# A change to a kernel

A Trainium2 kernel in raw Bass for eight cores. Each change is traced through the code before it is run; then its result is given, and at the end why.

## The inputs

From the reference program:

~~~python
D_MODEL = 1024
BATCH = 8
SEQ = 2048
DEPTH = 2
CHUNK = 64
Q_BLOCK = 128
N_A = DEPTH // 2
N_B = DEPTH - N_A
CONV_W = 3
N_HEADS = 8
QK_NOPE = 128
QK_ROPE = 64
V_HEAD = 128
Q_LORA = 384
KV_LORA = 256
D_FF = 2816
ROPE_THETA = 10000.0
EPS = 1e-6
NEG_INF = -1e30
MAX_POS_OFFSET = 8192
kernel_name = 'yoco_shortconv_mla_convffn'
def setup_inputs(seed: int = 0) -> dict:
    key = jax.random.key(seed)
    ks = jax.random.split(key, 32)
    f32 = jnp.float32
    resid = (2 * DEPTH) ** -0.5
    def w(k, shape, fan_in, extra=1.0):
        return jax.random.normal(k, shape, f32) * (fan_in ** -0.5) * extra
    def gain(k, shape):
        return 1.0 + 0.02 * jax.random.normal(k, shape, f32)
    x = jax.random.normal(ks[0], (BATCH, SEQ, D_MODEL), f32)
    offsets = jax.random.randint(ks[1], (BATCH, 1), 0, MAX_POS_OFFSET, dtype=jnp.int32)
    positions = offsets + jnp.arange(SEQ, dtype=jnp.int32)[None, :]
    return {
        'x': x,
        'positions': positions,
        'attn_norm': gain(ks[2], (DEPTH, D_MODEL)),
        'ffn_norm': gain(ks[3], (DEPTH, D_MODEL)),
        'final_norm': gain(ks[4], (D_MODEL,)),
        'sc_w_in': w(ks[5], (N_A, D_MODEL, 3 * D_MODEL), D_MODEL),
        'sc_conv_w': w(ks[6], (N_A, CONV_W, D_MODEL), CONV_W),
        'sc_w_out': w(ks[7], (N_A, D_MODEL, D_MODEL), D_MODEL, resid),
        'kv_in_norm': gain(ks[8], (D_MODEL,)),
        'w_dkv': w(ks[9], (D_MODEL, KV_LORA), D_MODEL),
        'kv_latent_norm': gain(ks[10], (KV_LORA,)),
        'w_kr': w(ks[11], (D_MODEL, QK_ROPE), D_MODEL),
        'w_uk': w(ks[12], (KV_LORA, N_HEADS * QK_NOPE), KV_LORA),
        'w_uv': w(ks[13], (KV_LORA, N_HEADS * V_HEAD), KV_LORA),
        'w_dq': w(ks[14], (N_B, D_MODEL, Q_LORA), D_MODEL),
        'q_latent_norm': gain(ks[15], (N_B, Q_LORA)),
        'w_uq': w(ks[16], (N_B, Q_LORA, N_HEADS * (QK_NOPE + QK_ROPE)), Q_LORA),
        'w_o': w(ks[17], (N_B, N_HEADS * V_HEAD, D_MODEL), N_HEADS * V_HEAD, resid),
        'ffn_w_up': w(ks[18], (DEPTH, D_MODEL, 2 * D_FF), D_MODEL),
        'ffn_conv_w': w(ks[19], (DEPTH, CONV_W, D_FF), CONV_W),
        'ffn_conv_b': 0.02 * jax.random.normal(ks[20], (DEPTH, D_FF), f32),
        'ffn_w_down': w(ks[21], (DEPTH, D_FF, D_MODEL), D_FF, resid),
    }
~~~

## The kernel

This version passes the check below. Parts that the changes do not touch are left out, as marked.

~~~python
import contextlib
import math
import numpy as np
import concourse.bass as bass
import concourse.mybir as mybir
from concourse.bass_utils import run_bass_kernel_spmd
F32 = mybir.dt.float32
BF16 = mybir.dt.bfloat16
I32 = mybir.dt.int32
ALU = mybir.AluOpType
AF = mybir.ActivationFunctionType
S = 2048
D = 1024
NTT = 4
TT = 512
DFF = 2816
NHC = 22
GRP = 4
NHEAD = 8
EPS = 1e-6
SCALE = 192.0 ** -0.5
TWO_PI = 2.0 * math.pi
PI_LIM = 3.1415925
K = 1024
VW = 130
HSLOT = 12 * K + 16 * VW * 2
C_ATTN = 0
C_FFN = 16
C_FINAL = 32
C_KVIN = 40
C_KVLAT = 48
C_QLAT = 50
# ... lines 33 to 35 left out
C_INVF = 256
C_SIGN = 257
C_BIAS = 258
C_NCOL = 264
GROUPS = [(g0, min(g0 + GRP, NHC)) for g0 in range(0, NHC, GRP)]
# ... lines 41 to 46 left out
        self.after = {}
    def up(self, event, by=1):
        self.value += by
        assert event not in self.after, event
        self.after[event] = self.value
        return self.sem, by
    def at(self, event):
        return self.sem, (0 if self.known is None else self.known[event])
# ... lines 55 to 58 left out
    def wait_ge(self, sem, value):
        if value > self.seen.get(sem.name, 0):
            self.q.wait_ge(sem, value)
            self.seen[sem.name] = value
class Banks:
    def __init__(self):
        self.bank = {}
        self.before = {}
# ... lines 67 to 76 left out
    def take(self, name, product):
        r = self.rings[name]
        b = r[0][r[1] % len(r[0])]
        r[1] += 1
# ... lines 81 to 94 stand in the diff
    for name, ids in (("mb", range(6)), ("nb", (6, 7)), ("s", (0, 1, 2)), ("o", (3, 4, 5)), ("m7", (6, 7))):
        bk.ring(name, ids)
    ring = {"main": "mb"}
    def put(*some):
        for st in some:
            kind = st[0]
            if kind == "sqm":
                if st[2] == 0:
                    bk.take("mb" if st[1][0] in ("lq", "lk") else "nb", ("norm", st[1]))
            elif kind in ("unit", "oc", "up", "down", "lat", "kr", "krj"):
                bk.take("mb", st)
            elif kind in ("qx", "qn", "kn", "qp", "vh"):
                bk.take(ring["main"], st)
            elif kind == "score":
                bk.take("s", st)
            elif kind == "pv" and st[3] == 0:
                bk.take("o", ("o",) + st[1:3] + (0,))
                bk.take("o", ("o",) + st[1:3] + (1,))
            steps.append(st)
    def fill(lists, i):
# ... lines 115 to 150 stand in the diff
            unit(j, tt, f[j])
    for j in range(4):
# ... lines 153 to 158 stand in the diff
            unit(j, tt)
        if j + 2 < 8:
            put(("win", j + 2))
# ... lines 162 to 168 stand in the diff
        def up(j, tt, downs=()):
            put(("up", l, j, tt, 0))
            if opening:
                put(*opening.pop(0))
            put(("up", l, j, tt, 1))
            if opening:
                put(*opening.pop(0))
            put(("taps", l, j, tt))
            while lag:
                put(lag.pop(0))
            silu, gate = ("silu", l, j, tt), ("gate", l, j, tt)
            if downs:
                put(silu, *downs)
                put(gate)
            else:
                lag.extend((silu, gate))
            for _ in range(2):
                if fillers:
                    put(fillers.pop(0))
        put(("dn", l, 0), ("dn", l, 1))
        for gi in range(LASTG + 1):
# ... lines 190 to 195 stand in the diff
            per = len(todo) // ((g1 - g0) * NTT)
            order = [(j, tt) for j in range(g0, g1) for tt in range(NTT)]
            if gi == 0:
# ... lines 199 to 208 left out
            if 0 < gi < LASTG:
                put(("dn", l, gi + 1))
        put(*fillers)
        put(*lag)
# ... lines 213 to 219 stand in the diff
            fill(beside, i)
        put(("kr", tt), ("table", tt))
        fill(beside, 5)
        q, k = ("lq", tt), ("lk", tt)
        return [[("sq", q, 0, 2)], [("sq", q, 2, 1), ("sqm", q, 0, 2), ("krj", tt)],
                [("sq", k, 0, 2), ("sqm", q, 2, 1)], [("fin", q), ("sqm", k, 0, 2)],
# ... lines 226 to 237 stand in the diff
        pair, out = (hd + 1) // 2, []
        for tt in range(NTT):
            some = [(kind, hd, tt) for kind in ("qn", "kn", "vh")]
            if pair < NHEAD // 2 and tt // 2 == (hd + 1) % 2:
                some = [("qx", pair, tt)] + some[:2] + [("qp", pair, tt)] + some[2:]
# ... lines 243 to 251 left out
        return [(kind, 0, tt) for kind in ("qx", "qn", "kn", "qp", "vh")]
    put(("blank", 0))
    for i, p in enumerate([(kind, 0, 0) for kind in ("qx", "qn", "kn", "vh")]):
# ... lines 255 to 261 stand in the diff
            first.setdefault(i, []).append(p)
    first[28] = [("wa", "uq", 2), ("wa", "qr", 2)]
    blocks = [(hd, qt, kb) for hd in range(NHEAD) for qt in range(NTT) for kb in range(4 * qt + 4)]
# ... lines 265 to 269 left out
    for i, (hd, qt, kb) in enumerate(blocks):
# ... lines 271 to 287 left out
        if kb == 4 * qt + 1:
            put(("even", hd, qt, 0))
        elif kb == 4 * qt + 3:
            put(("even", hd, qt, 1))
# ... lines 292 to 316 stand in the diff
    steps, bk = plan()
    def dram(name, shape, dt, kind="ExternalInput"):
        return nc.dram_tensor(name, shape, dt, kind=kind).ap()
    xT_d = dram("xT", [NTT, 128, 8 * TT], F32)
# ... lines 321 to 328 left out
    wkr_d = dram("w_kr", [128, 8 * 128], F32)
    wuk_d = dram("w_uk", [128, 2 * 1024], F32)
    wuv_d = dram("w_uv", [128, 2 * 1024], F32)
    wdq_d = dram("w_dq", [128, 8 * 384], F32)
# ... lines 333 to 338 stand in the diff
            def __init__(self, name, nbytes):
                h = stack.enter_context(nc.sbuf_tensor("sb_" + name, [128, nbytes // 2], BF16))
                self.view = {BF16: h[:, :], F32: h[:, :].bitcast(F32), I32: h[:, :].bitcast(I32)}
            def at(self, off, n, dt=BF16, p0=0, p1=128):
                sz = 2 if dt == BF16 else 4
                return self.view[dt][p0:p1, off // sz: off // sz + n]
        hbuf = Mem("h", 64 * K)
        A = Mem("A", 32 * K)
        B = Mem("B", 2 * HSLOT + 2 * VW)
        W1 = Mem("W1", 4 * K)
        W2 = Mem("W2", 12 * K)
        W3 = Mem("W3", 12 * K)
        W4 = Mem("W4", 16 * K)
        Dg = Mem("Dg", 512 + 8 * K)
        E = Mem("E", 18 * K)
        cst = Mem("cst", 4 * C_NCOL)
        cb = Mem("cb", 1024)
# ... lines 356 to 361 stand in the diff
            signals[name] = sig
            return sig
        signals = {}
        pe_done = signal("pe_done")
        act_done = signal("act_done")
        dve_done = signal("dve_done")
        pool_done = signal("pool_done")
        cst_in, cb_in, pos_in = signal("cst_in"), signal("cb_in"), signal("pos_in")
        x_in = [signal("x0_in_%d" % i) for i in range(4)] + [signal("x%d_in" % t) for t in range(1, NTT)]
        win_in = [signal("win_in_%d" % i) for i in range(4)]
# ... lines 372 to 377 left out
        wqr_in = [signal("wqr_in_%d" % i) for i in range(2)]
        sin_moved = [signal("sin_moved_%d" % t) for t in range(NTT)]
        cos_moved = [signal("cos_moved_%d" % t) for t in range(NTT)]
        kr_moved = signal("kr_moved")
# ... lines 382 to 387 stand in the diff
        ones = cb.at(0, 128)
        Jm = cb.at(256, 128)
        ident = cb.at(512, 128)
        swap = cb.at(768, 128)
        def bank(product, lo=0, hi=TT, p0=0, p1=128):
            return banks[bk.bank[product]][p0:p1, lo:hi]
        def H(c, tt, n=1):
            return hbuf.at((tt * 8 + c) * 2 * K, n * TT, F32)
        def As(c, tt):
            return A.at((tt * 8 + c) * K, TT)
# ... lines 398 to 402 left out
        def panel(oc):
            return W4.at(oc * 2 * K, 1024)
        def up_slot(j):
            return W3.at((j % 3) * 4 * K, 2048)
        def dn_slot(gi):
            g0, g1 = GROUPS[gi]
            return W4.at((gi % 2) * 8 * K, (g1 - g0) * 1024).rearrange("p (j n) -> p j n", j=g1 - g0)
        def ab(j, tt):
            return Bs(((j // GRP) % 2) * 4 + j % GRP, tt)
# ... lines 412 to 435 left out
        def ckv(c, tt):
            return Dg.at((c * 4 + tt) * K, TT)
        def cq(c, tt):
            return W3.at((c * 4 + tt) * K, TT)
        def kr(tt, p1=128):
            return W2.at(8 * K + tt * K, TT, BF16, 0, p1)
        def raw(tt, c, n=1):
            return (E.at(c * 2 * K, n * TT, F32), B.at(HSLOT + 2 * c * K, n * TT, F32))[tt % 2]
# ... lines 444 to 447 left out
        def values_first(hd):
            at = (hd % 2) * HSLOT // 2 + 4 * K
            v = B.view[BF16]
            return bass.AP(v.tensor, v.offset + at, [list(v.ap[0]), [HSLOT - at, 2], [1, 129]])
        def flat_out(hd, qt, qb=0, n=4):
            return E.at((8, 9, 14, 15)[qt] * K + qb * 256, n * 128)
        def pt(i):
# ... lines 455 to 469 stand in the diff
                sq_no[st] = len(sq_no)
        sq_of = {i: st for st, i in sq_no.items()}
        def sq_slot(st):
            return sq.at((sq_no[st] % 2) * 2 * K, st[3] * TT)
# ... lines 474 to 477 left out
        for st in steps:
# ... lines 479 to 481 left out
        for st in exp_no:
# ... lines 483 to 487 left out
        def tensor(q):
# ... lines 489 to 492 left out
            for st in steps:
                kind = st[0]
                if kind == "sqm":
                    _, nm, c0, n = st
# ... lines 497 to 500 left out
                    pe.wait_ge(*act_done.at(("sq",) + st[1:]))
                    for i in range(n):
                        ins = q.matmul(bank(product), ones, sq_slot(("sq",) + st[1:])[:, i * TT:(i + 1) * TT],
                                       start=(c0 + i == 0), stop=(c0 + i == N_CHUNKS.get(nm[0], 8) - 1))
                    ins.then_inc(*pe_done.up(st))
                elif kind == "unit":
                    _, j, tt, gi = st
                    slot, w = win_slot(j)
# ... lines 509 to 525 stand in the diff
                            src = Bs(k, tt)
# ... lines 527 to 534 stand in the diff
                    wv = up_slot(j).rearrange("p (k t n) -> p k t n", k=8, t=2)
# ... lines 536 to 542 stand in the diff
                    if kind == "down":
                        _, l, gi, tt, oc = st
                        gis = (gi,)
                    else:
                        _, which, oc, tt = st
                        l = int(which[-1])
                        gis = (LASTG - 1, LASTG)
                    bank_free(st)
                    todo = [(gi, j) for gi in gis for j in range(*GROUPS[gi])]
# ... lines 552 to 558 stand in the diff
                    tt = st[1]
                    bank_free(st)
                    pe.wait_ge(*pool_done.at(("fold", "kr" if kind == "kr" else "dq" if st[2] >= 2 else "dkv", 7)))
                    for k in range(8):
                        if kind == "kr":
                            w = wkr[:, k, :]
                        elif st[2] >= 2:
# ... lines 566 to 572 stand in the diff
                    bank_free(st)
                    pe.wait_ge(*dve_done.at(("read", ("kr", st[1]))))
                    q.matmul(bank(st), Jm, RTk, start=True, stop=True).then_inc(*pe_done.up(st))
                elif kind == "qp":
                    bank_free(st)
                    pe.wait_ge(*dve_done.at(("read", ("qx",) + st[1:])))
                    q.matmul(bank(st), swap, qsin(st[2]), start=True, stop=True).then_inc(*pe_done.up(st))
                elif kind in ("qx", "qn"):
                    _, which, tt = st
                    if kind == "qn":
                        wq = wuq_slot(which)
                        pe.wait_ge(*wuq_in[which % 2].at(which))
                    else:
                        wq = wqr_slot(which)
                        pe.wait_ge(*wqr_in[which % 2].at(which))
                    bank_free(st)
                    for k in range(3):
                        pe.wait_ge(*dve_done.at(("sc", ("lq", tt), k)))
                        ins = q.matmul(bank(st), wq[:, k, :], cq(k, tt), start=(k == 0), stop=(k == 2))
                    ins.then_inc(*pe_done.up(st))
                elif kind == "kn":
                    _, hd, tt = st
                    pe.wait_ge(*wuk_in.at("w_uk"))
                    bank_free(st)
                    for k in range(2):
                        pe.wait_ge(*dve_done.at(("sc", ("lk", tt), k)))
                        ins = q.matmul(bank(st), wukv[:, k, hd * 128:(hd + 1) * 128], ckv(k, tt),
# ... lines 600 to 627 left out
                elif kind == "pv":
                    _, hd, qt, kb = st
# ... lines 630 to 632 left out
                    for qb in range(c0 // 128, 4):
# ... lines 634 to 638 left out
                        if kb == 0 and qb % 2 == 0:
                            ins = q.matmul(bank(o, 0, 258), p, values_first(hd), start=True, stop=False)
                        else:
                            ins = q.matmul(bank(o, lo, lo + 129), p, values(hd)[:, kb, 0:129], start=False,
                                           stop=(qb % 2 == 1 and kb == 4 * qt + qb))
                    ins.then_inc(*pe_done.up(st))
        def scalar(q):
            act = Engine(q)
            for st in steps:
                kind = st[0]
                if kind == "sq":
                    _, nm, c0, n = st
# ... lines 651 to 665 stand in the diff
                    last = [s_ for s_ in sq_no if s_[1] == nm][-1]
                    before = fin_before.get(st)
                    act.wait_ge(*pe_done.at(("sqm",) + last[1:]))
                    act.wait_ge(*dve_done.at("eps"))
                    if before is not None:
                        act.wait_ge(*dve_done.at(("sc", before, N_CHUNKS.get(before[0], 8) - 1)))
                    q.activation(out=ninv(nm), in_=bank(("norm", nm)), func=AF.Ln, bias=ccol_eps,
# ... lines 673 to 678 stand in the diff
                    if conv_no[st] >= 2:
                        act.wait_ge(*dve_done.at(("read", ("unit",) + conv_of[conv_no[st] - 2][1:] + (1,))))
                    act.wait_ge(*pe_done.at(g))
                    q.copy(out=E.at((conv_no[st] % 2) * 2 * K, TT, F32), in_=bank(g)).then_inc(*act_done.up(("read", g)))
                elif kind == "taps":
                    _, l, j, tt = st
# ... lines 685 to 688 left out
                    q.copy(out=Dg.at(512 + tt * 2 * K, TT, F32), in_=bank(g)).then_inc(*act_done.up(("read", g)))
                elif kind == "silu":
                    _, l, j, tt = st
                    i = taps_no[("taps", l, j, tt)]
                    if i >= 2:
                        act.wait_ge(*dve_done.at(("read", ("up",) + taps_of[i - 2][1:] + (1,))))
# ... lines 695 to 697 left out
                elif kind == "sin":
                    for tt in range(NTT):
                        act.wait_ge(*dve_done.at(("rot", tt, 8)))
                        q.activation(out=T0(tt), in_=T0(tt), func=AF.Sin, bias=ccol(C_BIAS),
                                     scale=ccol(C_SIGN)).then_inc(*act_done.up(("sin", tt)))
                elif kind == "lat":
                    _, tt, c = st
# ... lines 705 to 734 left out
        for st in steps:
# ... lines 736 to 740 left out
        for st in steps:
# ... lines 742 to 748 left out
        def vector(q):
# ... lines 750 to 752 left out
            q.memset(ccol_eps, EPS).then_inc(*dve_done.up("eps"))
            def add_to_h(product, oc, tt):
                dve.wait_ge(*pe_done.at(product))
                if ("h", oc, tt) in dve_done.after:
                    dve.wait_ge(dve_done.sem, dve_done.after[("h", oc, tt)])
                q.tensor_tensor(out=H(oc, tt), in0=bank(product), in1=H(oc, tt), op=ALU.add).then_inc(
                    *dve_done.up(("read", product)))
                dve_done.after[("h", oc, tt)] = dve_done.value
            def evict(product, dst, p1=128):
                dve.wait_ge(*pe_done.at(product))
# ... lines 763 to 778 stand in the diff
                    m0 = 512 + (i % 3) * 2560
                    y = E.at((2 + i % 2) * 2 * K, TT, F32)
# ... lines 781 to 788 left out
                    dve.wait_ge(*act_done.at(("read", ("unit", j, tt, 0))))
                    q.tensor_tensor(out=Dg.at(m0, TT, F32), in0=bank(u), in1=E.at((i % 2) * 2 * K, TT, F32),
                                    op=ALU.mult).then_inc(*dve_done.up(("read", u)))
                    dve.wait_ge(*dve_done.at(("read", u)))
# ... lines 793 to 914 left out
                elif kind == "even":
                    _, hd, qt, half = st
# ... lines 917 to 919 left out
                    if hd:
                        dve.wait_ge(*turned[qt].at((hd - 1, qt)))
                    dve.wait_ge(*pe_done.at(("pv", hd, qt, 4 * qt + 2 * half + 1)))
                    q.reciprocal(out=inv, in_=bank(o, 128, 258)[:, ::129]).then_inc(*dve_done.up(("inv", hd, qt, half)))
                    dve.wait_ge(*dve_done.at(("inv", hd, qt, half)))
                    for i in range(2):
                        ins = q.tensor_scalar(out=flat_out(hd, qt, 2 * half + i, 1),
                                              in0=bank(o, i * 129, i * 129 + 128), scalar1=inv[:, i:i + 1],
                                              scalar2=None, op0=ALU.mult)
                    ins.then_inc(*dve_done.up(("read", o)))
        def gpsimd(q):
            pool = Engine(q)
            def fold(name, dst, off, ncol, gcol):
                for k in range(8):
                    q.tensor_scalar(out=dst[:, k, :], in0=W2.at(off + k * ncol * 4, ncol, F32), scalar1=ccol(gcol + k),
                                    scalar2=None, op0=ALU.mult).then_inc(*pool_done.up(("fold", name, k)))
# ... lines 936 to 950 stand in the diff
            for st in steps:
                kind = st[0]
# ... lines 953 to 956 left out
                elif kind == "wup":
                    _, l, j = st
# ... lines 959 to 962 left out
                    else:
                        pool.wait_ge(*pe_done.at(("qn", NHEAD - 1, 3)))
                    q.dma_start(out=up_slot(j), in_=wup_d[l, j], max_dma_last_dim=4096).then_inc(
                        *wup_in[j % 3].up((l, j), 16))
                elif kind == "dn":
                    _, l, gi = st
                    g0, g1 = GROUPS[gi]
                    if gi >= 2:
                        pool.wait_ge(*pe_done.at(("down", l, gi - 2, 3, 7)))
                    else:
                        pool.wait_ge(*pe_done.at(("oc", ("w_out", "w_o")[l], 7, 3)))
                    q.dma_start(out=dn_slot(gi), in_=wdn_d[l, g0:g1].rearrange("j p n -> p j n"),
                                max_dma_last_dim=4096).then_inc(*dn_in[gi % 2].up((l, gi), 16))
# ... lines 976 to 981 stand in the diff
                elif kind == "stage" and st[1] == 2:
                    pool.wait_ge(*kvst_in[2].at("w"))
                    fold("dq", wdq, 0, 384, C_ATTN + 8)
                elif kind == "wa":
                    if st[1] == "uk":
                        pool.wait_ge(*pe_done.at(("down", 0, 3, 3, 7)))
                        q.dma_start(out=wuk, in_=wuk_d[:, :], max_dma_last_dim=4096).then_inc(*wuk_in.up("w_uk", 16))
                    elif st[1] == "uv":
                        pool.wait_ge(*pe_done.at(("oc", "down0", 7, 3)))
                        q.dma_start(out=wuv, in_=wuv_d[:, :], max_dma_last_dim=4096).then_inc(*wuv_in.up("w_uv", 16))
                    else:
                        n = st[2]
                        if n < 2:
                            pool.wait_ge(*pe_done.at(("oc", "down0", 7, 3)))
                        else:
                            pool.wait_ge(*pe_done.at(("qn" if st[1] == "uq" else "qx", n - 2, 3)))
                        if st[1] == "uq":
                            q.dma_start(out=wuq_slot(n), in_=wuq_d[n].rearrange("p (k n) -> p k n", k=3),
                                        max_dma_last_dim=4096).then_inc(*wuq_in[n % 2].up(n, 16))
                        else:
                            q.dma_start(out=wqr_slot(n), in_=wqr_d[n].rearrange("p (k n) -> p k n", k=3),
                                        max_dma_last_dim=4096).then_inc(*wqr_in[n % 2].up(n, 16))
                elif kind == "krj" and st[1] == 3:
                    pool.wait_ge(*pe_done.at(("lat", 3, 1)))
                    q.memset(W1.at(0, S, BF16, 0, 64), 0.0).then_inc(*pool_done.up("zero odd kr"))
                elif kind == "wo":
                    oc = st[1]
                    pool.wait_ge(*pe_done.at(("vh", NHEAD - 1, 3)))
                    q.dma_start(out=panel(oc), in_=wo_d[oc], max_dma_last_dim=4096).then_inc(*wo_in[oc].up("w_o", 16))
        def sync(q):
            sp = Engine(q)
# ... lines 1013 to 1024 stand in the diff
                elif kind == "stage" and st[1] == 1:
                    sp.wait_ge(*pool_done.at(("fold", "kr", 7)))
                    q.dma_start(out=W2.at(0, 3072, F32), in_=wdq_d[:, :]).then_inc(*kvst_in[2].up("w", 16))
                elif kind == "rot" and st[2] == 0:
                    tt = st[1]
                    if tt:
                        sp.wait_ge(*dve_done.at(("rot", tt - 1, 6)))
                    q.dma_start(out=E.at(8 * K, TT, I32), in_=pos_d[:, tt * TT:(tt + 1) * TT]).then_inc(
                        *pos_in.up(tt, 16))
                elif kind == "table":
                    tt = st[1]
                    sp.wait_ge(*dve_done.at(("read", ("kr", tt))))
# ... lines 1037 to 1039 left out
                    sp.wait_ge(*sin_moved[tt].at(96))
                    q.dma_start(out=T0(tt)[64:128, :], in_=T0(tt)[0:64, :]).then_inc(*cos_moved[tt].up("cos", 16))
                elif kind == "krj" and st[1] == 3:
                    sp.wait_ge(*pe_done.at(("lat", 3, 1)))
                    sp.wait_ge(*dve_done.at(("read", st)))
                    q.dma_start(out=W1.at(0, S, BF16, 64, 128), in_=W2.at(8 * K, S, BF16, 0, 64)).then_inc(
                        *kr_moved.up("kr", 16))
                elif kind == "turn":
                    _, hd, qt = st
                    for half in range(2):
                        sp.wait_ge(*dve_done.at(("read", ("o", hd, qt, half))))
                    if hd >= 6:
                        sp.wait_ge(*dve_done.at(("read", ("qx", 3, 3))))
                    q.dma_start_transpose(out=As(hd, qt).rearrange("p (b n) -> p b n", b=4),
# ... lines 1054 to 1067 stand in the diff
            block.vector(vector)
            block.gpsimd(gpsimd)
            block.sync(sync)
    return nc, {name: sig.after for name, sig in signals.items()}
def build():
    _, known = build_once(None)
# ... lines 1074 to 1076 left out
def _kchunk(w):
    K, N = w.shape
    return np.ascontiguousarray(w.reshape(K // 128, 128, N).transpose(1, 0, 2))
def _prep_shared(inp):
    f = np.float32
    sh = {}
    cst = np.zeros((128, C_NCOL), f)
    def put(col, vec):
        n = vec.shape[0] // 128
        cst[:, col:col + n] = vec.reshape(n, 128).T
# ... lines 1087 to 1099 left out
    half = 32
# ... lines 1101 to 1111 left out
    cb[:, 384:512] = (pp[:, None] == (pp[None, :] ^ 32)).astype(f)
    cb[:, 128:256] = (pp[:, None] % 64 == pp[None, :] % 64).astype(f)
    sh["cb"] = cb
# ... lines 1115 to 1125 stand in the diff
    sh["w_down"] = np.ascontiguousarray(inp["ffn_w_down"].reshape(2, NHC, 128, 1024))
    sh["w_dkv"] = _kchunk(inp["w_dkv"]).reshape(128, 8 * 256)
    wkr = inp["w_kr"]
# ... lines 1129 to 1134 left out
    sh["w_uq"] = np.ascontiguousarray(wuq[..., 0:128].transpose(2, 0, 1, 3)).reshape(8, 128, 3 * 128)
    wqr = wuq[..., 128:192].reshape(128, 3, 4, 128)
    sh["w_qr"] = np.ascontiguousarray(wqr.transpose(2, 0, 1, 3)).reshape(4, 128, 3 * 128)
# ... lines 1138 to 1144 stand in the diff
def run(inputs, trace=False):
    inp = {k: np.asarray(v) for k, v in inputs.items()}
# ... lines 1147 to 1149 left out
    sh = _prep_shared(inp)
    in_maps = []
    for b in range(8):
        m = dict(sh)
        m.update(_prep_core(inp, b))
        in_maps.append(m)
# ... lines 1156 to 1163 stand in the diff
    return out
~~~

## The check

Each version is built for the chip and then run in the instruction-level simulator with its race detector on. The run must end, and the outputs must be finite and agree with the reference within bounds. A version can fail by a data race, a semaphore race, a deadlock, NaN or inf, wrong values, a read of memory that it has not written, or a refusal by the build. The simulator fills memory that was never written with NaN and refuses most reads of bytes that still belong to an earlier tile. The race detector takes semaphore waits and drains, with what follows from them, as order. Queue order serves between TensorE's matmuls and transposes, except in the row-tile case below; on another engine it does not order a compute instruction's write after an earlier compute instruction's read, whatever the distance. It also counts as data races, when nothing orders them, two engines on one PSUM bank and 32-partition quadrant, reads included; two matmuls from different row tiles of one tiling mode into one bank and quadrant; and two Pool instructions in which different Q7 cores both read or both write the same 16 partitions, the cores being counted from each operand's start partition. A wait on an engine's compute instruction covers its earlier compute instructions. Most reads of SBUF or PSUM bytes last written under another tensor's name are refused, padding included.

## Change 1, to the kernel above

~~~diff
--- before.py
+++ after.py
@@ -81,14 +81,8 @@
         self.bank[product] = b
         self.before[product] = self.holder.get(b)
         self.holder[b] = product
-def closing(nm, n):
-    out = [[] for _ in range(n)]
-    out[0] = [("sq", nm, 6, 2), ("sqm", nm, 4, 2)]
-    out[1] = [("sqm", nm, 6, 2)]
-    out[2] = [("fin", nm)]
-    for c in range(8):
-        out[3 + c * (n - 3) // 8].append(("sc", nm, c))
-    return out
+def closing(nm):
+    return [[("bfin", nm, 3)], [("bsc", nm, 3)]]
 def plan():
     steps = []
     bk = Banks()
@@ -115,36 +109,35 @@
         if i < len(lists):
             put(*lists[i])
     def squares(nm):
-        return [("sq", nm, c, 2) for c in (0, 2, 4, 6)]
-    def sums(nm):
-        return [("sqm", nm, c, 2) for c in (0, 2, 4, 6)]
+        return [("bsq", nm, b) for b in range(4)]
+    def inverses(nm):
+        return [("bfin", nm, b) for b in range(4)]
     def scales(nm):
-        return [("sc", nm, c) for c in range(8)]
-    def opened(nm):
-        return [[("sq", nm, 6, 2), ("sqm", nm, 4, 2)], [("sqm", nm, 6, 2)], [("fin", nm)] + scales(nm)[0:2]] + [
-            scales(nm)[i:i + 2] for i in (2, 4, 6)]
+        return [("bsc", nm, b) for b in range(4)]
     def out_tiles(which, tt, nm, beside=()):
         for oc in range(8):
             put(("oc", which, oc, tt))
             fill(beside, oc)
+            if oc % 2:
+                put(("bsq", nm, oc // 2))
+            elif oc:
+                put(("bfin", nm, oc // 2 - 1))
             if oc in (3, 5, 7):
-                put(("sq", nm, oc - 3, 2))
-            if oc in (5, 7):
-                put(("sqm", nm, oc - 5, 2))
+                put(("bsc", nm, oc // 2 - 1))
     def unit(j, tt, beside=()):
         for gi in range(3):
             put(("unit", j, tt, gi))
             fill(beside, gi)
         put(("conv", j, tt))
     def beside_units(nm):
-        q, m, sc = squares(nm), sums(nm), scales(nm)
+        q, f, sc = squares(nm), inverses(nm), scales(nm)
         if nm == ("n0", 1):
-            return [[], [[], q[0:2], q[2:4] + m[0:2]], [m[2:4], [("fin", nm)], sc[0:3]], [sc[3:6], sc[6:8]]]
-        return [[q[0:1], q[1:2] + m[0:1], q[2:3] + m[1:2]], [q[3:4] + m[2:3], m[3:4], [("fin", nm)]],
-                [sc[0:3], sc[3:6], sc[6:8]], []]
-    for a, b in zip(squares(("n0", 0)), sums(("n0", 0))):
-        put(a, b)
-    put(("fin", ("n0", 0)), *scales(("n0", 0)))
+            return [[], [[], q[0:1], f[0:1] + q[1:2]], [sc[0:1] + f[1:2] + q[2:3], sc[1:2] + f[2:3] + q[3:4],
+                                                        sc[2:3] + f[3:4]], [sc[3:4]]]
+        return [[q[0:1], f[0:1] + q[1:2], sc[0:1] + f[1:2]], [q[2:3], sc[1:2] + f[2:3] + q[3:4], f[3:4]],
+                [sc[2:3], sc[3:4]], []]
+    for some in zip(squares(("n0", 0)), inverses(("n0", 0)), scales(("n0", 0))):
+        put(*some)
     for tt in range(3):
         f = beside_units(("n0", tt + 1))
         for j in range(4):
@@ -153,6 +146,7 @@
         unit(j, 3)
         if j < 2:
             put(("win", j + 4))
+    put(("gain", "n1"))
     bk.resize("mb", 8)
     for j in range(4, 8):
         for tt in range(NTT):
@@ -162,7 +156,7 @@
     bk.resize("mb", 6)
     def proj_stage(which, n):
         for tt in range(NTT):
-            out_tiles(which, tt, (n, tt), closing((n, tt - 1), 8) if tt else ())
+            out_tiles(which, tt, (n, tt), closing((n, tt - 1)) if tt else ())
     def ffn(l, first, opening):
         fillers = []
         lag = []
@@ -190,6 +184,8 @@
             g0, g1 = GROUPS[gi]
             if l == 0 and gi in (0, 1, 2):
                 put(("stage", gi))
+            if l == 1 and gi == 1:
+                put(("gain", "n4"))
             if l == 0 and gi == 3:
                 fillers.extend(("rot", tt, i) for tt in range(NTT) for i in range(9))
             todo = [("down", l, gi - 1, tt, oc) for tt in range(NTT) for oc in range(8)] if 0 < gi < LASTG else []
@@ -213,7 +209,7 @@
         bk.resize("mb", 6)
     put(*[("wup", 0, j) for j in range(3)])
     proj_stage("w_out", "n1")
-    ffn(0, True, opened(("n1", 3)))
+    ffn(0, True, closing(("n1", 3)))
     def kvq(tt, beside):
         for i, c in enumerate((2, 3, 4, 0, 1)):
             put(("lat", tt, c))
@@ -226,12 +222,12 @@
                 [("fin", k), ("sc", q, 0), ("sc", q, 1)], [("sc", q, 2), ("sc", k, 0), ("sc", k, 1)]]
     put(("sin",), ("wa", "uk"))
     out_tiles("down0", 0, ("n2", 0))
-    out_tiles("down0", 1, ("n2", 1), closing(("n2", 0), 8))
-    out_tiles("down0", 2, ("n2", 2), closing(("n2", 1), 8))
-    lat = kvq(0, closing(("n2", 2), 6))
+    out_tiles("down0", 1, ("n2", 1), closing(("n2", 0)))
+    out_tiles("down0", 2, ("n2", 2), closing(("n2", 1)))
+    lat = kvq(0, closing(("n2", 2)))
     out_tiles("down0", 3, ("n2", 3), lat)
     put(("wa", "uq", 0), ("wa", "qr", 0), ("wa", "uv"), ("wa", "uq", 1), ("wa", "qr", 1))
-    lat = kvq(1, closing(("n2", 3), 6))
+    lat = kvq(1, closing(("n2", 3)))
     lat = kvq(2, lat)
     lat = kvq(3, lat)
     def head_pieces(hd):
@@ -255,7 +251,7 @@
         put(p)
         fill(lat, i)
     put(("qp", 0, 0), *lat[4] + lat[5])
-    put(("blank", 1))
+    put(("blank", 1), ("gain", "n3"))
     first = {}
     for tt, slots in ((1, (0, 0, 2, 1, 4)), (2, (6, 7, 13, 8, 15)), (3, (17, 18, 25, 20, 27))):
         for i, p in zip(slots, first_pieces(tt)):
@@ -292,25 +288,12 @@
             put(("turn", hd, qt))
     bk.restart("mb")
     proj_stage("w_o", "n3")
-    ffn(1, False, opened(("n3", 3)))
-    for tt in range(3):
-        out_tiles("down1", tt, ("n4", tt), closing(("n4", tt - 1), 8) if tt else ())
+    ffn(1, False, closing(("n3", 3)))
+    for tt in range(NTT):
+        out_tiles("down1", tt, ("n4", tt), closing(("n4", tt - 1)) if tt else ())
         if tt:
             put(("store", tt - 1))
-    last, beside = ("n4", 3), closing(("n4", 2), 8)
-    for oc in range(8):
-        put(("oc", "down1", oc, 3))
-        fill(beside, oc)
-        if oc in (3, 5):
-            put(("sq", last, oc - 3, 2))
-        if oc == 5:
-            put(("sqm", last, 0, 2))
-        if oc == 6:
-            put(("sq", last, 4, 1), ("sq", last, 5, 1), ("sqm", last, 2, 2))
-    put(("sq", last, 6, 1), ("sqm", last, 4, 1), ("sqm", last, 5, 1))
-    put(("store", 2))
-    put(("sq", last, 7, 1), ("sqm", last, 6, 1), ("sqm", last, 7, 1), ("fin", last), *scales(last))
-    put(("last store",))
+    put(("bfin", ("n4", 3), 3), ("bsc", ("n4", 3), 3), ("last store",))
     return steps, bk
 def build_once(known):
     nc = bass.Bass("TRN2", target_bir_lowering=False)
@@ -333,6 +316,7 @@
     wuq_d = dram("w_uq", [8, 128, 3 * 128], F32)
     wqr_d = dram("w_qr", [4, 128, 3 * 128], F32)
     wo_d = dram("w_o", [8, 128, 8 * 128], F32)
+    gain_d = dram("gains", [4, 128, D], F32)
     out_d = dram("outT", [NTT, 128, 8 * TT], F32, kind="ExternalOutput")
     with contextlib.ExitStack() as stack:
         class Mem:
@@ -356,6 +340,7 @@
         sq = Mem("sq", 4 * K)
         rsb = Mem("rs", 2 * K)
         hal = Mem("hal", 64)
+        stat = Mem("stat", 640)
         banks = [stack.enter_context(nc.psum_tensor("ps%d" % i, [128, TT], F32)) for i in range(8)]
         def signal(name):
             sig = Signal(stack.enter_context(nc.semaphore(name)), None if known is None else known[name])
@@ -382,6 +367,8 @@
         wo_in = [signal("wo_in_%d" % i) for i in range(8)]
         turned = [signal("turned_%d" % i) for i in range(NTT)]
         out_done = signal("out_done")
+        gain_in = signal("gain_in")
+        across = [signal("across_%d" % i) for i in range(4)]
         def ccol(i):
             return cst.at(4 * i, 1, F32)
         ccol_eps = ccol(C_NCOL - 1)
@@ -455,15 +442,29 @@
             return E.at(i * K, TT)
         def nsrc(nm, c, n=1):
             st, tt = nm
-            return raw(tt, 2 + c, n) if st == "lq" else raw(tt, c, n) if st == "lk" else H(c, tt, n)
+            return raw(tt, 2 + c, n) if st == "lq" else raw(tt, c, n)
         def ndst(nm, c):
             st, tt = nm
-            return cq(c, tt) if st == "lq" else ckv(c, tt) if st == "lk" else H(c, tt) if st == "n4" else As(c, tt)
+            return cq(c, tt) if st == "lq" else ckv(c, tt)
         def ninv(nm):
-            return {"lq": B.at(HSLOT + 11 * K, TT, F32), "lk": B.at(HSLOT + 13 * K, TT, F32)}.get(nm[0], rsb.at(0, TT, F32))
+            return {"lq": B.at(HSLOT + 11 * K, TT, F32), "lk": B.at(HSLOT + 13 * K, TT, F32)}[nm[0]]
+        gain = sq.at(0, D, F32)
+        def ssum(nm, b):
+            return stat.at(16 * (4 * int(nm[0][1]) + nm[1]) + 4 * b, 1, F32)
+        def sinv(nm, b):
+            return stat.at(320 + 16 * (4 * int(nm[0][1]) + nm[1]) + 4 * b, 1, F32)
+        def rows(nm, b):
+            if nm[0] != "n2":
+                return E.at((10 + 2 * b) * K, D)
+            return W3.at((2 + 4 * b) * K, D) if b < 3 else rsb.at(0, D)
+        def norm_before(nm):
+            return (nm[0], nm[1] - 1) if nm[1] else ("n%d" % (int(nm[0][1]) - 1), 3)
+        def normed(eng, nm):
+            for b in range(4):
+                eng.wait_ge(*across[b].at((nm, b)))
         N_CHUNKS = {"lq": 3, "lk": 2}
         N_FEAT = {"lq": 384.0, "lk": 256.0}
-        N_GAIN = {"n0": C_ATTN, "n1": C_FFN, "n2": None, "n3": C_FFN + 8, "n4": C_FINAL, "lq": C_QLAT, "lk": C_KVLAT}
+        N_GAIN = {"lq": C_QLAT, "lk": C_KVLAT}
         sq_no = {}
         for st in steps:
             if st[0] == "sq":
@@ -509,17 +510,15 @@
                     wv = w.rearrange("p (k t n) -> p k t n", k=8, t=3)
                     pe.wait_ge(*win_in[slot].at(j))
                     bank_free(st)
+                    normed(pe, ("n0", tt))
                     for k in range(8):
-                        pe.wait_ge(*dve_done.at(("sc", ("n0", tt), k)))
                         ins = q.matmul(bank(st), wv[:, k, (1, 2, 0)[gi], :], As(k, tt), start=(k == 0), stop=(k == 7))
                     ins.then_inc(*pe_done.up(st))
                 elif kind == "oc" and st[1] in ("w_out", "w_o"):
                     _, which, oc, tt = st
-                    wv = panel(oc).rearrange("p (k n) -> p k n", k=8)
+                    b, half = oc // 2, oc % 2
                     if which == "w_out":
                         pe.wait_ge(*wout_in.at("w_out"))
-                    else:
-                        pe.wait_ge(*wo_in[oc].at("w_o"))
                     bank_free(st)
                     for k in range(8):
                         if which == "w_out":
@@ -527,8 +526,10 @@
                             pe.wait_ge(*dve_done.at(("z", k, tt)))
                         else:
                             src = As(k, tt)
+                            pe.wait_ge(*wo_in[k].at("w_o"))
                             pe.wait_ge(*turned[tt].at((k, tt)))
-                        ins = q.matmul(bank(st), wv[:, k, :], src, start=(k == 0), stop=(k == 7))
+                        ins = q.matmul(bank(st), src[:, b * 128:(b + 1) * 128], panel(k)[:, half * TT:(half + 1) * TT],
+                                       start=(k == 0), stop=(k == 7))
                     ins.then_inc(*pe_done.up(st))
                 elif kind == "up":
                     _, l, j, tt, half = st
@@ -536,7 +537,7 @@
                     pe.wait_ge(*wup_in[j % 3].at((l, j)))
                     bank_free(st)
                     for k in range(8):
-                        pe.wait_ge(*dve_done.at(("sc", (("n1", "n3")[l], tt), k)))
+                        normed(pe, (("n1", "n3")[l], tt))
                         ins = q.matmul(bank(st), wv[:, k, half, :], As(k, tt), start=(k == 0), stop=(k == 7))
                     ins.then_inc(*pe_done.up(st))
                 elif kind == "down" or kind == "oc":
@@ -552,7 +553,8 @@
                     for gi, j in todo:
                         pe.wait_ge(*dn_in[gi % 2].at((l, gi)))
                         pe.wait_ge(*dve_done.at(("read", ("up", l, j, tt, 1))))
-                        ins = q.matmul(bank(st), dn_slot(gi)[:, j - GROUPS[gi][0], oc * 128:(oc + 1) * 128], ab(j, tt),
+                        ins = q.matmul(bank(st), ab(j, tt)[:, oc // 2 * 128:(oc // 2 + 1) * 128],
+                                       dn_slot(gi)[:, j - GROUPS[gi][0], oc % 2 * TT:(oc % 2 + 1) * TT],
                                        start=((gi, j) == todo[0]), stop=((gi, j) == todo[-1]))
                     ins.then_inc(*pe_done.up(st))
                 elif kind in ("lat", "kr"):
@@ -566,7 +568,7 @@
                             w = wdq[:, k, (st[2] - 2) * 128:(st[2] - 1) * 128]
                         else:
                             w = wdkv[:, k, st[2] * 128:(st[2] + 1) * 128]
-                        pe.wait_ge(*dve_done.at(("sc", ("n2", tt), k)))
+                        normed(pe, ("n2", tt))
                         ins = q.matmul(bank(st), w, As(k, tt), start=(k == 0), stop=(k == 7))
                     ins.then_inc(*pe_done.up(st))
                 elif kind == "krj":
@@ -651,15 +653,10 @@
                     if sq_no[st] >= 2:
                         act.wait_ge(*pe_done.at(("sqm",) + sq_of[sq_no[st] - 2][1:]))
                     for c in range(c0, c0 + n):
-                        if nm[0] == "n0":
-                            act.wait_ge(*(x_in[c // 2].at("x") if nm[1] == 0 else x_in[3 + nm[1]].at("x")))
-                        elif nm[0] == "lq":
+                        if nm[0] == "lq":
                             act.wait_ge(*act_done.at(("read", ("lat", nm[1], 2 + c))))
-                        elif nm[0] == "lk":
+                        else:
                             act.wait_ge(*act_done.at(("read", ("lat", nm[1], c))))
-                        else:
-                            which = {"n1": "w_out", "n2": "down0", "n3": "w_o", "n4": "down1"}[nm[0]]
-                            act.wait_ge(*dve_done.at(("read", ("oc", which, c, nm[1]))))
                     q.activation(out=sq_slot(st), in_=nsrc(nm, c0, n), func=AF.Square).then_inc(*act_done.up(st))
                 elif kind == "fin":
                     nm = st[1]
@@ -673,6 +670,33 @@
                                  scale=1.0 / N_FEAT.get(nm[0], float(D))).then_inc(*act_done.up(("read", ("norm", nm))))
                     act.wait_ge(*act_done.at(("read", ("norm", nm))))
                     q.activation(out=ninv(nm), in_=ninv(nm), func=AF.Exp, scale=-0.5).then_inc(*act_done.up(st))
+                elif kind == "bsq":
+                    _, nm, b = st
+                    if nm[0] == "n0":
+                        act.wait_ge(*(x_in[b].at("x") if nm[1] == 0 else x_in[3 + nm[1]].at("x")))
+                    else:
+                        which = {"n1": "w_out", "n2": "down0", "n3": "w_o", "n4": "down1"}[nm[0]]
+                        act.wait_ge(*dve_done.at(("read", ("oc", which, 2 * b, nm[1]))))
+                        act.wait_ge(*dve_done.at(("read", ("oc", which, 2 * b + 1, nm[1]))))
+                    if nm == ("n3", 0) and b == 2:
+                        for qt in (2, 3):
+                            act.wait_ge(*turned[qt].at((NHEAD - 1, qt)))
+                    if nm != ("n0", 0):
+                        before = norm_before(nm)
+                        if before[0] == "n4":
+                            act.wait_ge(*act_done.at(("bsq", before, b)))
+                        else:
+                            act.wait_ge(*across[b].at((before, b)))
+                    q.activation(out=rows(nm, b), in_=H(2 * b, nm[1], 2), func=AF.Square,
+                                 accum_out=ssum(nm, b)).then_inc(*act_done.up(st))
+                elif kind == "bfin":
+                    _, nm, b = st
+                    act.wait_ge(*dve_done.at("eps"))
+                    act.wait_ge(*act_done.at(("bsq", nm, b)))
+                    q.activation(out=sinv(nm, b), in_=ssum(nm, b), func=AF.Ln, bias=ccol_eps,
+                                 scale=1.0 / D).then_inc(*act_done.up(("ln", nm, b)))
+                    act.wait_ge(*act_done.at(("ln", nm, b)))
+                    q.activation(out=sinv(nm, b), in_=sinv(nm, b), func=AF.Exp, scale=-0.5).then_inc(*act_done.up(st))
                 elif kind == "conv":
                     _, j, tt = st
                     g = ("unit", j, tt, 0)
@@ -763,16 +787,24 @@
                 q.tensor_copy(out=dst, in_=bank(product, 0, TT, 0, p1)).then_inc(*dve_done.up(("read", product)))
             for st in steps:
                 kind = st[0]
-                if kind == "sc":
+                if kind == "bsc":
+                    _, nm, b = st
+                    dst = H(2 * b, nm[1], 2) if nm[0] == "n4" else rows(nm, b)
+                    dve.wait_ge(*act_done.at(("bfin", nm, b)))
+                    if nm[0] == "n2":
+                        q.tensor_scalar(out=dst, in0=H(2 * b, nm[1], 2), scalar1=sinv(nm, b), scalar2=None,
+                                        op0=ALU.mult).then_inc(*dve_done.up(st))
+                    else:
+                        dve.wait_ge(*gain_in.at(nm[0]))
+                        q.scalar_tensor_tensor(out=dst, in0=H(2 * b, nm[1], 2), scalar=sinv(nm, b), in1=gain,
+                                               op0=ALU.mult, op1=ALU.mult).then_inc(*dve_done.up(st))
+                elif kind == "sc":
                     _, nm, c = st
+                    if nm == ("lq", 2):
+                        normed(dve, ("n2", 3))
                     dve.wait_ge(*act_done.at(("fin", nm)))
-                    col = N_GAIN[nm[0]]
-                    if col is None:
-                        q.tensor_tensor(out=ndst(nm, c), in0=nsrc(nm, c), in1=ninv(nm), op=ALU.mult).then_inc(
-                            *dve_done.up(st))
-                    else:
-                        q.scalar_tensor_tensor(out=ndst(nm, c), in0=nsrc(nm, c), scalar=ccol(col + c), in1=ninv(nm),
-                                               op0=ALU.mult, op1=ALU.mult).then_inc(*dve_done.up(st))
+                    q.scalar_tensor_tensor(out=ndst(nm, c), in0=nsrc(nm, c), scalar=ccol(N_GAIN[nm[0]] + c),
+                                           in1=ninv(nm), op0=ALU.mult, op1=ALU.mult).then_inc(*dve_done.up(st))
                 elif kind == "conv":
                     _, j, tt = st
                     i = conv_no[st]
@@ -936,15 +968,23 @@
             def load_win(j):
                 slot, w = win_slot(j)
                 q.dma_start(out=w, in_=win_d[j], max_dma_last_dim=4096).then_inc(*win_in[slot].up(j, 16))
+            def load_x(tt):
+                q.dma_start(out=H(0, tt, 8), in_=xT_d[tt], max_dma_last_dim=4096).then_inc(*x_in[3 + tt].up("x", 16))
             q.dma_start(out=cb.at(0, 512), in_=cb_d[:, :], max_dma_last_dim=4096).then_inc(*cb_in.up("cb", 16))
             pool.wait_ge(*x_in[1].at("x"))
             load_win(0)
             pool.wait_ge(*x_in[3].at("x"))
             load_win(1)
+            pool.wait_ge(*win_in[0].at(0))
+            load_x(1)
             pool.wait_ge(*win_in[1].at(1))
             load_win(2)
             pool.wait_ge(*x_in[4].at("x"))
             load_win(3)
+            pool.wait_ge(*win_in[2].at(2))
+            load_x(2)
+            pool.wait_ge(*win_in[3].at(3))
+            load_x(3)
             pool.wait_ge(*x_in[6].at("x"))
             q.dma_start(out=W4.at(0, 8 * K).rearrange("p (o n) -> p o n", o=8), in_=wout_d.rearrange("o p n -> p o n"),
                         max_dma_last_dim=4096).then_inc(*wout_in.up("w_out", 16))
@@ -976,6 +1016,7 @@
                 elif kind == "stage" and st[1] == 1:
                     pool.wait_ge(*cst_in.at("cst"))
                     pool.wait_ge(*kvst_in[0].at("w"))
+                    normed(pool, ("n1", 3))
                     fold("dkv", wdkv, 0, 256, C_KVIN)
                     pool.wait_ge(*kvst_in[1].at("w"))
                     fold("kr", wkr, 8 * K, 128, C_KVIN)
@@ -1013,12 +1054,25 @@
             q.dma_start(out=cst.at(0, C_NCOL, F32), in_=cst_d[:, :]).then_inc(*cst_in.up("cst", 16))
             for i in range(4):
                 q.dma_start(out=H(2 * i, 0, 2), in_=xT_d[0, :, i * 1024:(i + 1) * 1024]).then_inc(*x_in[i].up("x", 16))
-            for tt, slot in ((1, 0), (2, 2), (3, 3)):
-                sp.wait_ge(*win_in[slot].at(slot))
-                q.dma_start(out=H(0, tt, 8), in_=xT_d[tt]).then_inc(*x_in[3 + tt].up("x", 16))
+                if i == 0:
+                    q.dma_start(out=gain, in_=gain_d[0]).then_inc(*gain_in.up("n0", 16))
             for st in steps:
                 kind = st[0]
-                if kind == "stage" and st[1] == 0:
+                if kind == "bsc" and st[1][0] != "n4":
+                    _, nm, b = st
+                    sp.wait_ge(*dve_done.at(st))
+                    q.dma_start_transpose(
+                        out=A.at(nm[1] * 8 * K, 8 * TT).rearrange("p (k n) -> p k n", k=8)[:, :, b * 128:(b + 1) * 128],
+                        in_=rows(nm, b)).then_inc(*across[b].up((nm, b), 16))
+                elif kind == "gain":
+                    if st[1] == "n3":
+                        for nm, last in ((("lq", 3), 2), (("lk", 3), 0)):
+                            sp.wait_ge(*pe_done.at(("sqm", nm, last, 1 if last else 2)))
+                    else:
+                        sp.wait_ge(*dve_done.at(("bsc", ({"n1": "n0", "n4": "n3"}[st[1]], 3), 3)))
+                    q.dma_start(out=gain, in_=gain_d[{"n1": 1, "n3": 2, "n4": 3}[st[1]]]).then_inc(
+                        *gain_in.up(st[1], 16))
+                elif kind == "stage" and st[1] == 0:
                     sp.wait_ge(*pe_done.at(("unit", 7, 3, 2)))
                     q.dma_start(out=W2.at(0, 2048, F32), in_=wdkv_d[:, :]).then_inc(*kvst_in[0].up("w", 16))
                     q.dma_start(out=W2.at(8 * K, 1024, F32), in_=wkr_d[:, :]).then_inc(*kvst_in[1].up("w", 16))
@@ -1054,14 +1108,14 @@
                                           in_=flat_out(hd, qt)).then_inc(*turned[qt].up((hd, qt), 16))
                 elif kind == "store":
                     tt = st[1]
-                    sp.wait_ge(*dve_done.at(("sc", ("n4", tt), 7)))
+                    sp.wait_ge(*dve_done.at(("bsc", ("n4", tt), 3)))
                     q.dma_start(out=out_d[tt], in_=H(0, tt, 8)).then_inc(*out_done.up(tt, 16))
                 elif kind == "last store":
-                    for c, n in ((0, 2), (2, 2), (4, 2), (6, 1), (7, 1)):
-                        sp.wait_ge(*dve_done.at(("sc", ("n4", 3), c + n - 1)))
-                        q.dma_start(out=out_d[3, :, c * TT:(c + n) * TT], in_=H(c, 3, n)).then_inc(
-                            *out_done.up((3, c + n - 1), 16))
-                    sp.wait_ge(*out_done.at((3, 7)))
+                    for b in range(4):
+                        sp.wait_ge(*dve_done.at(("bsc", ("n4", 3), b)))
+                        q.dma_start(out=out_d[3, :, 2 * b * TT:2 * (b + 1) * TT], in_=H(2 * b, 3, 2)).then_inc(
+                            *out_done.up((3, b), 16))
+                    sp.wait_ge(*out_done.at((3, 3)))
         with nc.Block() as block:
             block.tensor(tensor)
             block.scalar(scalar)
@@ -1115,11 +1169,10 @@
     w_in = _kchunk(inp["sc_w_in"][0])
     w_in = w_in.reshape(128, 8, 3, 8, 128).transpose(3, 0, 1, 2, 4)
     sh["w_in"] = np.ascontiguousarray(w_in).reshape(8, 128, 8 * 3 * 128)
-    def panels(w):
-        t = _kchunk(w).reshape(128, 8, 8, 128).transpose(2, 0, 1, 3)
-        return np.ascontiguousarray(t).reshape(8, 128, 8 * 128)
-    sh["w_out"] = panels(inp["sc_w_out"][0])
-    sh["w_o"] = panels(inp["w_o"][0])
+    gains = np.stack([inp["attn_norm"][0], inp["ffn_norm"][0], inp["ffn_norm"][1], inp["final_norm"]]).astype(f)
+    sh["gains"] = np.ascontiguousarray(np.broadcast_to(gains[:, None, :], (4, 128, D)))
+    sh["w_out"] = np.ascontiguousarray(inp["sc_w_out"][0].reshape(8, 128, D))
+    sh["w_o"] = np.ascontiguousarray(inp["w_o"][0].reshape(8, 128, D))
     wup = np.stack([_kchunk(inp["ffn_w_up"][l]) for l in range(2)])
     wup = wup.reshape(2, 128, 8, 2, NHC, 128).transpose(0, 4, 1, 2, 3, 5)
     sh["w_up"] = np.ascontiguousarray(wup).reshape(2, NHC, 128, 8 * 2 * 128)
@@ -1138,7 +1191,7 @@
     return sh
 def _prep_core(inp, b):
     x = inp["x"][b]
-    xT = np.ascontiguousarray(x.T.reshape(8, 128, NTT, TT).transpose(2, 1, 0, 3)).reshape(NTT, 128, 8 * TT)
+    xT = np.ascontiguousarray(x.reshape(NTT, 4, 128, D).transpose(0, 2, 1, 3)).reshape(NTT, 128, 8 * TT)
     pos = np.ascontiguousarray(np.broadcast_to(inp["positions"][b].astype(np.int32)[None, :], (128, S)))
     return {"xT": xT, "pos": pos}
 _NC_CACHE = []
@@ -1156,8 +1209,8 @@
     res = run_bass_kernel_spmd(nc, in_maps, core_ids=list(range(8)), trace=trace)
     outs = []
     for b in range(8):
-        oT = np.asarray(res.results[b]["outT"]).reshape(NTT, 128, 8, TT)
-        outs.append(oT.transpose(0, 3, 2, 1).reshape(S, D))
+        oT = np.asarray(res.results[b]["outT"]).reshape(NTT, 128, 4, D)
+        outs.append(oT.transpose(0, 2, 1, 3).reshape(S, D))
     return np.stack(outs).astype(np.float32), res
 def kernel(**inputs):
     out, _ = run(inputs)
~~~

### Trace

1. The hunks in order.
 - Plan helpers: per-feature `sq/sqm/fin/sc` of the norms n0 to n4 becomes `bsq/bfin/bsc` per 128-token block.
 - `closing` shrinks to two lists; `gain` steps are added.
 - Declarations: `gains` input, `stat` (640 B), signals `gain_in` and `across[0..3]`.
 - Helpers: `gain` in `sq`, `rows` in E, W3 and `rsb`, `normed`.
 - PE: `unit`, `up`, `lat` and `kr` wait on `normed`; `oc` and `down` swap operands so that tokens land on PSUM partitions.
 - ACT and DVE: new norm code.
 - Pool: x loads for tt 1 to 3, and a fold wait.
 - SP: transposes into A, gain loads, stores.
 - Host: layouts of x, output, `w_out` and `w_o`.

2. Layout. `x.reshape(NTT, 4, 128, D).transpose(0, 2, 1, 3)` gives [tt, p, block, feature], so `H(2b, tt, 2)` is 1024 features of token block b. In `oc`, lhsT is `src[:, b*128:(b+1)*128]` ([128 features, 128 tokens]) and rhs is `panel(k)[:, half*TT:...]` ([128, 512]). The product is 128 tokens by 512 features in one bank, added into `H(oc)` with oc = 2b + half, which matches. `w_out.reshape(8, 128, D)` puts chunk k in panel k. `down` uses `dn_slot` rows of hidden chunk j, unchanged on the host, with halves by `oc % 2`. The output reshape `(NTT, 128, 4, D)` inverts the x layout.

3. Transpose. `rows` is [128 tokens, 1024]; the destination is `[:, :, b*128:(b+1)*128]` of a [128, 8, 512] view, so A(k, tt) column n gets feature k*128+p of token n. The existing `turn` has the same form with 4 blocks. It is 2-byte, 128 partitions, destination offset b*256 B (32-byte aligned), on SP, as the Trainium skill's DMA page requires. Both transpose users sit on SP, one stream, so the two-stream corruption does not arise.

4. Space, in bytes: 65536 + 32768 + 33156 + 4096 + 12288 + 12288 + 16384 + 8704 + 18432 + 1056 + 1024 + 4096 + 2048 + 64 + 640 = 212580; with B rounded up to 33184 it is 212608. The SBUF page gives 224 − 16, about 208 KiB. It fits, by under 400 bytes. In `stat`, the largest `ssum` offset is 16*19+12 = 316, and `sinv` ends at 640.

5. Step order of the norm. In `out_tiles`: oc1 `bsq` 0; oc2 `bfin` 0; oc3 `bsq` 1, `bsc` 0; ... oc7 `bsq` 3, `bsc` 2. `bfin` 3 and `bsc` 3 come from `closing`, in the next tile's first two fills, in `kvq`, or in `opening` at the first `up`; those of (n4,3) are put directly before `last store`. `beside_units` issues q0..3, f0..3 and sc0..3 in order for tt 1, 2 and 3. No block is missing.

6. Reuse of `rows`. Does ACT overwrite rows that a transpose still reads? `act.wait_ge(*across[b].at((before, b)))` stands before each `bsq` that has a transposed norm before it; (n1,3) precedes (n2,0), and (n2,3) precedes (n3,0). The DVE overwrite of the junk squares waits on `bfin`, which follows `bsq`. n4 is not transposed, so it waits on its own `bsq`. Each `across[b]` increment is thus ordered behind the previous one's completion, with no two DMAs in flight on one of these semaphores.

7. n2 rows in W3 at 2, 6 and 10 KiB. The up weights lay there: ACT waits DVE's read of the down0 tiles, which follows all `up` matmuls. `cq(c, tt)` for tt 2 and 3 covers exactly 2 to 4, 6 to 8 and 10 to 12 KiB. `normed(dve, ("n2", 3))` at `("lq", 2)` closes that; tt 0 and 1 use other KiB. Block 3 uses `rsb`, whose former user `ninv` for the n norms is gone.

8. n3 rows in E, 10 to 18 KiB, beside `pt` and `flat_out` at 8, 9, 14 and 15 KiB. Only b = 2 overlaps `flat_out`, and it waits `turned[2]` and `turned[3]`. The `pt` readers are PE matmuls before the w_o tiles whose DVE reads ACT awaits.

9. n3 transposes overwrite A while w_o still reads A of the same tt. Block b is written only after both tiles 2b and 2b+1 were added. Later tiles read other 128-token columns, so the bytes are disjoint. Turned writes were awaited by PE for every k. n1 over n0 and n2 over n1 follow the last matmul reading the older data through oc → DVE → SP.

10. Gain in `sq`. n1's load waits `bsc` (n0,3) 3. n3's load waits the last lq and lk sums, (2,1) and (0,2), matching the plan's `sqm` steps. n4's waits `bsc` (n3,3) 3. Do lq squares overwrite n1's gain early? They follow lat products, which need n2 transposes after DVE's n1 work. `gain_in` never has two loads pending, as each next load follows DVE's use of the former.

11. Weight folds. `normed(pool, ("n1", 3))` comes before the dkv fold; where `wdkv` lies is left out. The last of the transposes it needs is issued in group 0's opening, ahead of SP's stage 1, so no cycle. The pool prologue runs win0, win1, x1, win2, win3, x2, x3; each wait names an earlier DMA.

12. Removed waits. DVE's `sc` on H becomes `bsc`, which depends on ACT `bfin`, itself after `bsq` awaiting x or both adds. Later adds into H by DVE follow its own `bfin` wait, so ACT's read is over. `w_o` awaits `wo_in[k]` for each k, and dn's load awaits tile (7,3), the last reader of all panels. Whether the `cb_in` wait sits in the left-out `sqm` lines is not visible.

13. Operand rules. `scalar_tensor_tensor` reads H and gain from partition 0, with a [128,1] fp32 scalar. `accum_out` is fp32; the ScalarE page lists an accumulator output, and `bfin` waits on the semaphore before reading it. `eps` is awaited before Ln.

14. Stores. `bsc` 3 of tile tt−1 precedes `("store", tt - 1)`. The last store waits each block and then (3,3), the total of all seven DMAs.

15. Weighing. No printed line leaves a fault open. The riskiest new access is the n3 transpose into A beside w_o reads, closed by the column split of `src[:, b * 128:(b + 1) * 128]`. What remains is left-out use of E above 10 KiB during the FFN and the slim space margin. The forecast is a pass.

Verdict before the run: it passes the check (chance of passing: 76 in 100).

### Result

The version passed the check. It also gave the right result on a Trainium2 chip.

## Why change 1 passed

A near version failed with a data race:

~~~text
RaceCondition: Single-core race (core 0)
WRITE(sb_E) without proper synchronization with prior op READ(sb_E) that updates turned_2 to 128, but this WRITE only waited on turned_2 >= 112. The prior op is SDMA packets on HWDGE queue of SP (qSPDynamicHW) engines 0,1,2,3,4,5,6,7,8,9,10,11,12,13,14,15 (#114 on engine 0).
Prior Instruction I-15668 :  SP DmaTransposeAnt out=[dt.bfloat16@sb_A_set+11776:[[16384, 128], [128, 4], [1, 128]]] in=[dt.bfloat16@sb_E_set+7168:[[9216, 128], [1, 512]]] tile_src_rows=16 tile_src_cols=128  update:S[turned_2]+=16
[cut]
~~~

From that version to this one:

~~~diff
--- before.py
+++ after.py
@@ -679,4 +679,7 @@
                         act.wait_ge(*dve_done.at(("read", ("oc", which, 2 * b, nm[1]))))
                         act.wait_ge(*dve_done.at(("read", ("oc", which, 2 * b + 1, nm[1]))))
+                    if nm == ("n3", 0) and b == 2:
+                        for qt in (2, 3):
+                            act.wait_ge(*turned[qt].at((NHEAD - 1, qt)))
                     if nm != ("n0", 0):
                         before = norm_before(nm)
~~~

The weakest place is ACT's first n3 write over the `flat_out` bytes in E, block 2 of tile 0. `rows(("n3", 0), 2)` is `E.at(14 * K, D)`, 1024 bf16 values, so bytes 14 to 16 KiB. `flat_out` keeps the attention output of qt 2 at 14 KiB and of qt 3 at 15 KiB, 1 KiB each, and SP's `q.dma_start_transpose` reads them into A.

The `w_o` tiles of tt 0, which `bsq` awaits through DVE, wait, of the `turned` signals, only for `turned[0]` on PE. Without more, ACT knows of `turned[2]` only what DVE saw: `("even", 7, 2, ...)` waits for `turned[qt].at((hd - 1, qt))`, head 6, which is 7 × 16 = 112. Head 7's transpose raises it to 128.

The message says just this: `only waited on turned_2 >= 112`. Its read starts at element 7168 (14 KiB, qt 2) and its destination at element 11776 (23 KiB, head 7, qt 2). The one differing hunk adds `act.wait_ge(*turned[qt].at((NHEAD - 1, qt)))` for qt 2 and 3. The message names turned_2; the same race on qt 3 is likely, not run alone.

The rule is the DMA page's: a DMA's data is covered by its full semaphore count; a smaller value does not show that it has landed.

The trace in hindsight. Step 8 decided it: the 14 to 16 KiB overlap at b = 2 and the two `turned` waits. The recount agrees elsewhere: 212580 bytes, or 212608 with B rounded, under about 208 KiB; `stat` ends at 640; seven stores. Step 15 put the A transposes beside the `w_o` reads first in risk, while the near version broke at step 8's line. Step 8's `pt` readers and step 12's `cb_in` rested on left-out lines. The result settles for this run the doubts about `cb_in`, the space margin and E during the FFN.

To carry over. When a scratch buffer is placed over the source of an earlier DMA, find the last transfer that reads those bytes and check that the new writer waits, itself or through another engine, for its full count, since waits for an earlier transfer on another tile's semaphore or on the previous head's count do not cover it.
